# A change to a kernel

A Trainium2 kernel in raw Bass. Each change is traced through the code before it is run; then its result is given, and at the end why.

## The inputs

From the reference program:

~~~python
D_MODEL = 1024
BATCH = 1
SEQ = 1024
DEPTH = 1
GRID_W = 64
CTX_LEN = 256
N_MOD = 6
DIFF_HEADS = 4
DIFF_DH = 64
DIFF_VD = 2 * DIFF_DH
ATTN_WIDTH = DIFF_HEADS * DIFF_VD
HY_WIDTH = D_MODEL - ATTN_WIDTH
HY_ORDER = 2
HY_DIRS = 2
HY_EMB_DIM = 33
HY_BANDS = (HY_EMB_DIM - 1) // 2
HY_FILTER_ORDER = 64
HY_DECAY_TARGET = 1e-2
HY_FAST_DECAY_PCT = 0.3
HY_SLOW_DECAY_PCT = 1.5
Q_COLS = DIFF_HEADS * 2 * DIFF_DH
K_COLS = Q_COLS
V_COLS = ATTN_WIDTH
HY_COLS = (HY_ORDER + 1) * HY_WIDTH
IN_COLS = Q_COLS + K_COLS + V_COLS + HY_COLS
MIX_WIDTH = ATTN_WIDTH + HY_WIDTH
D_FF = 2816
SHORT_CONV = 3
ROPE_BASE = 10000.0
QBLOCK = 128
EPS = 1e-6
F32 = jnp.float32
CHUNK = 64
LEFT_CHUNKS = 8
HEAD_DIM = 64
N_HEADS_A = 8
N_HEADS_B = 8
WIDTH_A = N_HEADS_A * HEAD_DIM
WIDTH_B = N_HEADS_B * HEAD_DIM
MAX_REL = 128
N_REL = 2 * MAX_REL + 1
QUERY_BLOCK = 128
CONV_WIDTH = 3
IN_WIDTH = 3 * WIDTH_A + 3 * WIDTH_B + 2 * D_MODEL
_drawn_inputs = setup_inputs
def setup_inputs(seed=0):
    out = dict(first_inputs(seed))
    for name, value in second_inputs(seed + 1).items():
        if name != "x":
            out[name + "_2"] = value
    return out
def setup_inputs(seed=0):
    import zlib
    import numpy as np
    out = dict(_drawn_inputs(seed))
    spreads = {}
    factors = {'b_mod': 3.11,
     'norm_mix': 8.0,
     'norm_ffn': 8.0,
     'lam_q1': 8.0,
     'lam_k1': 8.0,
     'lam_q2': 5.138,
     'lam_k2': 22.221,
     'subln': 8.0,
     'hy_conv_b': 5.324,
     'hy_freq': 8.0,
     'hy_norm': 8.0,
     'ffn_conv_b': 8.0,
     'norm1_g_2': 5.795,
     'q_norm_g_2': 8.0,
     'k_norm_g_2': 8.0,
     'rel_bias_2': 6.343,
     'norm2_g_2': 3.804,
     'ffn_conv_b_2': 7.855}
    for name, (base, spread) in spreads.items():
        noise = np.random.default_rng([zlib.crc32(name.encode()), seed]).standard_normal(out[name].shape)
        drawn = base * np.exp(spread * noise) if base else spread * noise
        out[name] = __import__('jax').numpy.asarray(drawn.astype(out[name].dtype))
    for name, factor in factors.items():
        out[name] = (out[name] * factor).astype(out[name].dtype)
    return out
~~~

## The kernel

This version passes the check below. Parts that the changes do not touch are left out, as marked.

~~~python
from contextlib import ExitStack
import math
import numpy as np
import concourse.bass as bass
from concourse import mybir
F32 = mybir.dt.float32
F32R = mybir.dt.float32r
ALU = mybir.AluOpType
ACT = mybir.ActivationFunctionType
AX = mybir.AxisListType
DFF = 2816
NF = DFF // 128
# ... lines 13 to 21 left out
_o = 0
for _n, _c in SMALL:
    SOFF[_n] = _o
# ... lines 25 to 30 stand in the diff
    out = [("wmod", j) for j in range(8)]
    for o in range(2):
        for i in range(8):
# ... lines 34 to 41 left out
        out += [("wqkv", i), rest.pop(0)]
    for i in range(12):
        out += [("whyp", i), rest.pop(0)]
# ... lines 45 to 51 stand in the diff
        units(up, range(N_PRE))
        for i in range(NF):
            out.extend([(up, i, "first"), (up, NF + i, "rest" if i < N_PRE else "full")])
        for _ in range(2):
# ... lines 56 to 59 left out
    for _ in range(2):
# ... lines 61 to 67 left out
class Signal:
    def __init__(self, sem, by=1):
        self.sem, self.by, self.count, self.final, self.value = sem, by, 0, 0, {}
    def mark(self, *key):
        self.count += self.by
        assert self.final or key not in self.value, key
        assert not self.final or self.value[key] == self.count, key
        self.value[key] = self.count
        return self.sem, self.by
    def at(self, *key):
        assert not self.final or key in self.value, key
        return self.sem, self.value.get(key, self.by)
# ... lines 80 to 84 left out
    def then_inc(self, *a):
        return self
# ... lines 87 to 90 left out
class Engine:
    def __init__(self, x):
        self.x, self.seen = x, {}
    def wait_ge(self, sem, value):
        if self.seen.get(id(sem), 0) < value:
            self.seen[id(sem)] = value
            self.x.wait_ge(sem, value)
# ... lines 98 to 128 left out
class K:
    pass
class Pieces:
    def __init__(self, sched):
# ... lines 133 to 139 stand in the diff
            elif kind in PRODUCTS:
                for x in PRODUCTS[kind]:
                    self.add((j, x), pos, 1)
                    pos += 1
            self.last_of[j] = len(self.part) - 1
    def add(self, key, pos, n):
        self.index[key] = len(self.part)
        self.part.append(key)
        self.pos.append(pos)
        for h in range(n):
            self.held_by[pos + h] = key
    def before(self, p):
        n = 2 if self.part[p][1] is None else 1
        return [self.held_by[q - 2 * N_HL] for q in range(self.pos[p], self.pos[p] + n) if q - 2 * N_HL in self.held_by]
PRODUCTS = {"full": ("m1", "m6", "m5", "m7", "m2", "m3", "m4"), "rest": ("m6", "m5", "m7", "m3", "m4")}
def load_weights(k, e, upto):
# ... lines 156 to 163 stand in the diff
            elif before == "unit":
                e.wait_ge(*k.low.at(b, None))
            elif before == "first":
                e.wait_ge(*sums_of(k, b + 1).at(b + 1, "s4"))
                if (b + 1, "m2") in k.pieces.index:
# ... lines 169 to 184 stand in the diff
    e.wait_ge(*signal.at(j, "s1"))
    e.tensor_tensor(SX[:, 1, :], SX[:, 0, :], a[:, 0:512], ALU.subtract).then_inc(*signal.mark(j, "s2"))
    e.tensor_tensor(b[:, 0:512], a[:, 0:512], b[:, 0:512], ALU.subtract).then_inc(*signal.mark(j, "s3"))
    if before:
        e.wait_ge(*k.low.at(before, "m3"))
# ... lines 190 to 200 stand in the diff
    pos = k.pieces.pos[p]
    hl = k.HL[:, pos // 2 % N_HL]
    if k.pieces.part[p][1] is None:
        return hl[:, 0, :], hl[:, 1, :]
    return hl[:, 0, blk(pos % 2, 512)], hl[:, 1, blk(pos % 2, 512)]
def freed_by(k, p, done):
    return all(k.pieces.index[b] <= done for b in k.pieces.before(p))
def split_high(k, e, upto, done=None):
    if done is None:
        done = k.pieces.last_of.get(upto - 3, -1)
    last = k.pieces.last_of[min(upto, len(k.sched) - 1)]
    while k.next_high <= last:
        p = k.next_high
        j, x = k.pieces.part[p]
# ... lines 215 to 220 stand in the diff
            e.wait_ge(*k.used.get(b if b[1] else b[0], k.nothing))
        e.activation(part_slot(k, p)[0], src, ACT.Copy).then_inc(*k.high.mark(j, x))
def split_low(k, e, upto, done=None):
    if done is None:
        done = k.pieces.last_of.get(upto - 2, -1)
    last = k.pieces.last_of[min(upto, len(k.sched) - 1)]
    while k.next_low <= last:
        p = k.next_low
        j, x = k.pieces.part[p]
# ... lines 230 to 235 stand in the diff
def split_high_by(k, e, part):
    p = k.pieces.index[part]
    n = k.next_high
    while n < len(k.pieces.part) and freed_by(k, n, p):
        n += 1
    if n > k.next_high:
        split_high(k, e, k.pieces.part[n - 1][0], p)
def split_low_by(k, e, part):
    p = k.pieces.index[part]
    n = k.next_low
    while n < len(k.pieces.part) and freed_by(k, n, p):
        n += 1
    if n > k.next_low:
        split_low(k, e, k.pieces.part[n - 1][0], p)
def take(k, e, name, i):
    j = k.next_unit
# ... lines 252 to 260 stand in the diff
    return part_slot(k, k.pieces.index[j, x])
def mm3(e, out, lh, ll, rh, rl, first, last):
    e.matmul(out, lh, rh, start=first, stop=False)
# ... lines 264 to 276 left out
def table(k, n):
    return k.tables[n] if n < 16 else k.tables[15] + n - 15
def pe_start(k, e):
# ... lines 280 to 311 left out
    def mod(n):
        j, u, _ = take(k, e, "wmod", n)
# ... lines 314 to 319 left out
        k.used[j] = s.pe.at("mod", n)
# ... lines 321 to 328 left out
        part, ft = i // 4, i % 4
# ... lines 330 to 338 left out
        k.used[j] = s.pe.at("k", o, i)
# ... lines 340 to 450 left out
def dve_start(k, e):
# ... lines 452 to 466 left out
    e.tensor_tensor(lamb[:, 2:3], lamb[:, 1:2], lamb[:, 0:1], ALU.subtract).then_inc(*s.dve.mark("lam", 0))
    e.wait_ge(*s.dve.at("lam", 0))
    e.tensor_scalar(lamb[:, 3:4], lamb[:, 2:3], LAM_INIT, None, ALU.subtract).then_inc(*s.dve.mark("lam", 1))
    e.tensor_scalar(lamb[:, 4:5], k.sm("subln"), 1.0 - LAM_INIT, None, ALU.mult).then_inc(*s.dve.mark("subln"))
    a0, a1 = k.mlp_arg, k.mlp_turn
    for i in range(3):
# ... lines 473 to 477 left out
        e.tensor_scalar(a1, a1, MAG, None, ALU.subtract).then_inc(*s.dve.mark("arg", i, 2))
# ... lines 479 to 484 left out
    def low(o, mt):
        e.wait_ge(*s.act.at("hi", o, mt))
        e.tensor_tensor(H[:, 1, mt, :], k.eo[:, mt % 2, :], H[:, 0, mt, :].bitcast(F32), ALU.subtract).then_inc(*s.dve.mark("lo", o, mt))
    def filters(o, mt):
# ... lines 489 to 499 left out
        e.tensor_tensor(eo[:, 512:1024], hw[:, 0:512], hw[:, 512:1024], ALU.subtract).then_inc(*s.dve.mark("odd", o, mt))
# ... lines 501 to 573 left out
def sp_start(k, e):
    s, A = k.start, k.A
    e.dma_start(k.small[:, :], A["small"][:, :]).then_inc(*k.in_small.mark(0))
    e.dma_start(k.ident[:, :], A["ident"][:, :]).then_inc(*k.in_small.mark(1))
    e.dma_start(k.zf[:, :], A["zf"][:, :]).then_inc(*k.in_zf.mark(0))
    e.dma_start(k.w1[:, :], A["hy_w1"][:, :]).then_inc(*k.in_zf.mark(1))
    e.wait_ge(*s.dve.at("w23"))
    for a in range(2):
        for b in range(2):
            at = slice(64 * b, 64 * b + 64)
            e.dma_start(k.w23[at, 128 * a + 64 * b:128 * a + 64 * b + 64], A[f"hy_w{a + 2}"][:, :]).then_inc(*k.in_mlp.mark(2 + 2 * a + b))
    e.dma_start(k.fcol[:, :], A["fcol"][:, :]).then_inc(*k.in_filter.mark(0))
    e.dma_start(k.w4[0:64, :], A["hy_w4"][:, :]).then_inc(*k.in_filter.mark(1))
    e.dma_start(k.w4[64:128, :], A["hy_w4"][:, :]).then_inc(*k.in_filter.mark(2))
    e.dma_start(k.dl[:, :], A["deltas"][:, :]).then_inc(*k.in_filter.mark(3))
    e.dma_start(k.skip[:, :], A["skip"][:, :]).then_inc(*k.in_filter.mark(4))
    load_weights(k, e, 3)
    e.dma_start(k.xc0, A["ctxT"].rearrange("k p n -> p k n")).then_inc(*k.in_ctx.mark(0))
    for i in range(8):
        e.dma_start(k.X[:, i, :], A["xT"][i]).then_inc(*k.in_x[i].mark(0))
# ... lines 594 to 610 left out
def ev_free(k, e, key):
    before = k.slots_qkv[key][1]
    if before is None:
        return
    if before[0] == "rope" and before[2] == 1:
        e.wait_ge(*k.qkv.dve.at("radd", before[1]))
    else:
        e.wait_ge(*k.st_ev[k.slots_qkv[key][0]].at(*before))
def pe_qkv(k, e, free):
# ... lines 620 to 640 left out
    for u_ in range(4):
        j, uh, ul = take(k, e, "wqkv", 8 + u_)
        for i in range(8):
            for q in range(2):
                kt = 2 * u_ + q
                e.wait_ge(*s.dve.at("x_lo", kt, i // 4))
# ... lines 647 to 650 left out
        k.used[j] = s.pe.at("v", u_)
    for i in range(0, 8, 2):
        free[i], free[i + 1] = [s.dve.at("v", i)], [s.act.at("v", i)]
    for u_ in range(4):
        j, uh, ul = take(k, e, "wqkv", 8 + u_)
        for i in range(2):
            for q in range(2):
                kt = 2 * u_ + q
                e.wait_ge(*s.dve.at("c_lo", kt))
# ... lines 660 to 663 left out
        k.used[j] = s.pe.at("vc", u_)
# ... lines 665 to 683 left out
        k.used[j] = s.pe.at("qk", n)
# ... lines 685 to 705 left out
        k.used[j] = s.pe.at("hy", n)
# ... lines 707 to 724 left out
    unit = 32
# ... lines 726 to 758 left out
def dve_qkv(k, e):
# ... lines 760 to 762 left out
    def x_low(i, h):
        e.wait_ge(*s.act.at("x_hi", i, h))
        e.scalar_tensor_tensor(H[:, 1, i, blk(h, 512)], k.X[:, i, blk(h, 512)], k.modx[:, i:i + 1], H[:, 0, i, blk(h, 512)].bitcast(F32),
                               ALU.add, ALU.subtract).then_inc(*s.dve.mark("x_lo", i, h))
    def c_low(i):
        e.wait_ge(*s.act.at("c_hi", i))
        e.scalar_tensor_tensor(Hc[:, 1, i, :], k.xc[:, i, :], k.modc[:, i:i + 1], Hc[:, 0, i, :].bitcast(F32),
                               ALU.add, ALU.subtract).then_inc(*s.dve.mark("c_lo", i))
# ... lines 771 to 784 left out
    unit = 32
# ... lines 786 to 790 left out
        sl = k.slots_qkv["v", i // 2][0]
        e.tensor_copy(k.ev[:, sl, 0:512], PS[:, i, :]).then_inc(*s.dve.mark("v", i))
    def mod(n):
# ... lines 794 to 802 stand in the diff
            e.tensor_scalar(a, u, c, None, ALU.mult).then_inc(*s.dve.mark("mod", n))
        else:
            e.wait_ge(*s.dve.at("mod", n - 1))
            e.scalar_tensor_tensor(a, u, c, a, ALU.mult, ALU.add).then_inc(*s.dve.mark("mod", n))
        k.used[j] = s.dve.at("mod", n)
# ... lines 808 to 868 left out
def pool_qkv(k, e):
    s = k.qkv
    def store(key, dst, src):
        sl = k.slots_qkv[key][0]
        before = k.slots_qkv[key][1]
        if before and not (before[0] == "rope" and before[2] == 1):
            e.wait_ge(*k.st_ev[sl].at(*before))
# ... lines 876 to 914 left out
def sp_qkv(k, e):
    load_weights(k, e, 37)
    after(e, *k.start.every(), *k.st_ko)
    e.dma_start(k.xc, k.A["ctxT"].rearrange("k p n -> p k n")).then_inc(*k.in_ctx.mark(1))
    e.dma_start(k.rope[:, :, :], k.A["rope"][:, :, :]).then_inc(*k.in_rope.mark(0))
    e.dma_start(k.perm[:, :], k.A["perm"][:, :]).then_inc(*k.in_rope.mark(1))
# ... lines 921 to 926 left out
def pe_att1(k, e, free):
# ... lines 928 to 942 left out
    def turn(j, c):
# ... lines 944 to 948 left out
        x.then_inc(*s.pe.mark("turn", j, c))
        free[6] = [(s.dve if c else s.act).at("turn", j, c)]
    def values_of(g, kbs):
        if kbs[0] == 0:
            claim(7)
        for j in (2 * g, 2 * g + 1):
            for c in range(3):
                e.wait_ge(*(s.dve if c else s.act).at("turn", j, c))
# ... lines 957 to 992 left out
def act_att1(k, e):
# ... lines 994 to 998 left out
    def exponents(j, m):
        sj = j % 2
        if j >= 2:
            e.wait_ge(*(s.pe.at("turn", j - 2, 2) if m == 0 else s.dve.at("w", j - 2)))
# ... lines 1003 to 1005 left out
    def turn(j):
# ... lines 1007 to 1009 left out
        e.wait_ge(*s.pe.at("turn", j, 0))
        e.activation(k.WT1[:, g % 2, 0:4, blk(j % 2)], PS[:, 6, :].rearrange("p (k n) -> p k n", k=4), ACT.Copy).then_inc(*s.act.mark("turn", j, 0))
# ... lines 1012 to 1028 left out
    def high(g):
# ... lines 1030 to 1045 left out
def dve_att1(k, e):
# ... lines 1047 to 1065 left out
    def turn(j, c):
# ... lines 1067 to 1070 left out
        e.wait_ge(*s.pe.at("turn", j, c))
        e.tensor_copy(k.WT1[:, g % 2, 4 * c:4 * c + n, blk(j % 2)], PS[:, 6, 0:128 * n].rearrange("p (k n) -> p k n", k=n)).then_inc(*s.dve.mark("turn", j, c))
    def squares_of(g):
        at = blk(g, 2)
# ... lines 1075 to 1080 left out
    for j in range(36):
# ... lines 1082 to 1086 left out
        if j < 32:
            turn(j, 1)
            turn(j, 2)
        if pair_at(j, 2) is not None:
            squares_of(pair_at(j, 2))
def pool_att1(k, e):
    s, fac, O, H = k.att1, k.fac1, k.O1t, k.H
    after(e, *k.qkv.every())
    e.memset(k.power1[:, :], -0.5).then_inc(*s.pool.mark("power"))
    e.wait_ge(*s.pool.at("power"))
    for g in range(17):
        if g and g % 4 == 0 and g < 12:
            load_head(k, e, g // 4 + 1)
        if g < 16:
            at = blk(g, 2)
            e.wait_ge(*s.dve.at("ss", g))
            e.tensor_tensor(fac[:, 1, at], fac[:, 3, at], k.power1[:, :], ALU.pow).then_inc(*s.pool.mark("r", g))
        if g:
# ... lines 1105 to 1108 left out
            e.tensor_tensor(H[:, 1, (g - 1) // 4, at], o, H[:, 0, (g - 1) // 4, at].bitcast(F32), ALU.subtract).then_inc(*s.pool.mark("o_lo", g - 1))
def mirror_slot(k, c):
    return k.tp[:, c, :] if c < 2 else k.kt[:, c - 2, :]
def pe_hyena(k, e, free):
# ... lines 1113 to 1116 left out
    for o in range(2):
        for c, banks in [(0, range(6)), (1, range(6)), (2, range(6)), (0, (6, 7)), (1, (6, 7)), (2, (6, 7)), (3, range(8))]:
            e.wait_ge(*s.dve.at("plus", o, c))
            e.wait_ge(*(s.pool.at("minus", 0, c) if o == 0 and c < 3 else s.dve.at("minus", o, c)))
            for b in banks:
                claim(b)
                x = e.transpose(PS[:, b, blk(c)], mirror_slot(k, c)[:, blk(b)], k.ident[:, :])
                if c == 3:
                    x.then_inc(*s.pe.mark("turn", o, 3, b))
            if c < 3 and banks[-1] == 7:
                x.then_inc(*s.pe.mark("turn", o, c))
        for b in range(8):
            free[b] = [s.dve.at("p_lo", o, b)]
        for ft in range(8):
# ... lines 1131 to 1138 left out
            x.then_inc(*s.pe.mark("fwd", o, ft))
            k.used[j] = s.pe.at("fwd", o, ft)
            free[b] = free[b + 1] = [s.dve.at("kx", o, ft, 3)]
        whole = 5 + o
        for ft in range(whole):
# ... lines 1144 to 1154 left out
        for c in range(4):
# ... lines 1156 to 1158 left out
            for ft, pm in order:
# ... lines 1160 to 1163 left out
                _, uh, ul = held[ft]
# ... lines 1165 to 1171 left out
def act_hyena(k, e):
    s, PS, H, QR = k.hyena, k.PS, k.H, k.QR
    after(e, *k.att1.every())
    unit = k.unit_hyena
    for o in range(2):
        for b in range(8):
            pm, st = b // 4, b % 4
            if o:
                e.wait_ge(*s.pe.at("inv", 0, 3))
            e.wait_ge(*s.pe.at("turn", o, 3, b))
            e.activation(H[:, 0, 4 + st, blk(pm, 512)], PS[:, b, :], ACT.Copy).then_inc(*s.act.mark("p_hi", o, b))
# ... lines 1183 to 1190 stand in the diff
                split_high(k, e, unit + 3)
            unit += 1
        def square(c):
# ... lines 1194 to 1198 left out
            e.activation(k.tp[:, min(c, 1), :], k.z[:, c, :], ACT.Square).then_inc(*s.act.mark("sq", c))
# ... lines 1200 to 1215 left out
def dve_hyena(k, e):
    s, PS, H, QR = k.hyena, k.PS, k.H, k.QR
    z, tp, kt = k.z, k.tp, k.kt
    after(e, *k.att1.every())
    unit = k.unit_hyena
    def mirrored(o, c):
        a, m, t = z[:, c, 0:512], z[:, c, 1023:511:-1], mirror_slot(k, c)
        e.tensor_tensor(t[:, 0:512], a, m, ALU.add).then_inc(*s.dve.mark("plus", o, c))
        if o or c == 3:
            e.tensor_tensor(t[:, 512:1024], a, m, ALU.subtract).then_inc(*s.dve.mark("minus", o, c))
# ... lines 1226 to 1228 left out
    for o in range(2):
        for b in range(8):
            pm, st = b // 4, b % 4
            e.wait_ge(*s.act.at("p_hi", o, b))
            e.tensor_tensor(H[:, 1, 4 + st, blk(pm, 512)], PS[:, b, :], H[:, 0, 4 + st, blk(pm, 512)].bitcast(F32),
                            ALU.subtract).then_inc(*s.dve.mark("p_lo", o, b))
        def q_low(ft):
            e.wait_ge(*s.act.at("q_hi", o, ft))
            e.tensor_tensor(QR[:, 1, ft, :], tp[:, ft % 2, :], QR[:, 0, ft, :].bitcast(F32), ALU.subtract).then_inc(*s.dve.mark("q_lo", o, ft))
        for ft in range(8):
# ... lines 1239 to 1241 left out
            U, V = PS[:, b, :], PS[:, b + 1, :]
            kr, ki = kt[:, q, 0:512], kt[:, q, 512:1024]
            e.wait_ge(*s.pe.at("fwd", o, ft))
# ... lines 1245 to 1247 left out
                e.wait_ge(*s.dve.at("q_lo", o, ft - 2))
            e.tensor_tensor(tp[:, q, 0:512], U, kr, ALU.mult).then_inc(*s.dve.mark("kx", o, ft, 0))
            e.tensor_tensor(tp[:, q, 512:1024], V, kr, ALU.mult).then_inc(*s.dve.mark("kx", o, ft, 1))
# ... lines 1251 to 1257 stand in the diff
        for ft in range(8):
            if ft < 6 + o:
                split_low(k, e, unit + 2)
            unit += 1
        for c in range(4):
# ... lines 1263 to 1266 left out
            e.tensor_tensor(z[:, c, 1023:511:-1], a, b_, ALU.subtract).then_inc(*s.dve.mark("y", o, c, 1))
# ... lines 1268 to 1273 left out
            elif c > 1:
# ... lines 1275 to 1277 left out
                e.tensor_tensor(tp[:, 0, :], tp[:, 0, :], tp[:, 1, :], ALU.add).then_inc(*s.dve.mark("sum", c - 1))
# ... lines 1279 to 1281 left out
    e.tensor_tensor(tp[:, 0, :], tp[:, 0, :], tp[:, 1, :], ALU.add).then_inc(*s.dve.mark("sum", 3))
# ... lines 1283 to 1287 left out
    for h in range(2):
        for c in range(5):
# ... lines 1290 to 1293 left out
            if c in (1, 3):
                e.wait_ge(*s.act.at("hi", h, c - 1))
                e.tensor_tensor(H[:, 1, 3 + c, blk(h, 512)], z[:, c - 1, blk(h, 512)], H[:, 0, 3 + c, blk(h, 512)].bitcast(F32),
                                ALU.subtract).then_inc(*s.dve.mark("lo", h, c - 1))
def pool_hyena(k, e):
    s = k.hyena
    z, tp, kt, H = k.z, k.tp, k.kt, k.H
# ... lines 1301 to 1323 stand in the diff
    for h in range(2):
        for c in (1, 3):
            e.wait_ge(*s.act.at("hi", h, c))
            e.wait_ge(*s.dve.at("out", h, c))
# ... lines 1328 to 1334 stand in the diff
    e.wait_ge(*k.att1.pe.at("turn", 31, 2))
    for c in range(4):
        e.dma_start(k.z[:, c, :], k.d_hy[c]).then_inc(*k.in_z[c].mark(0))
class Half:
    def __init__(self, s, units, x_src, gate, tok, begun, first, gcol, shcol):
# ... lines 1340 to 1343 left out
        self.unit = [n for n, _ in both] + list(range(3, 13))
    def starts(self, t):
        return self.unit[t] not in self.unit[:t]
    def ends(self, t):
        return self.unit[t] not in self.unit[t + 1:]
# ... lines 1349 to 1418 left out
def act_halves(k, e, O):
    s, H = O.s, k.H
    for t, (n, h) in enumerate(O.seq):
# ... lines 1422 to 1428 left out
        if t >= 12:
            for i in (2 * (t - 12), 2 * (t - 12) + 1):
                e.wait_ge(*s.dve.at("o", i, 0))
                e.wait_ge(*s.pe.at("out", 10))
                high(e, O, i, H[:, 0, i, 0:512], res(k, i, 0)).then_inc(*s.act.mark("hi", i, 0))
def high(e, O, i, to, x):
    if O.shcol is None:
        return e.activation(to, x, ACT.Copy)
    return e.activation(to, x, ACT.Identity, bias=O.shcol(i))
# ... lines 1438 to 1452 left out
def dve_halves(k, e, O):
    s, PS, H = O.s, k.PS, k.H
    if O.shcol is not None:
        e.tensor_tensor(k.gsc[:, 32:36], k.modx[:, 28:32], k.modx[:, 24:28], ALU.subtract).then_inc(*s.dve.mark("shifts"))
    def low(i):
        e.wait_ge(*s.act.at("hi", i, 0))
        less(e, O, i, H[:, 1, i, 0:512], res(k, i, 0), H[:, 0, i, 0:512].bitcast(F32)).then_inc(*s.dve.mark("lo", i, 0))
    for t, (n, h) in enumerate(O.seq):
# ... lines 1461 to 1474 left out
        if n:
            a = k.acc2[:, h, :]
            e.wait_ge(*(s.dve.at("acc", h, n - 1) if n > 1 else s.act.at("sq", O.seq.index((0, h)))))
# ... lines 1478 to 1522 left out
def dve_block(k, e, O, q):
# ... lines 1524 to 1528 left out
    e.tensor_tensor(plain(k, "t1", q), res(k, q, 1), res(k, q, 0), ALU.subtract).then_inc(*s.dve.mark("t1", q))
# ... lines 1530 to 1533 left out
def dve_block_low(k, e, O, x, q):
# ... lines 1535 to 1537 left out
    e.tensor_tensor(lo, plain(k, x, q), hi.bitcast(F32), ALU.subtract).then_inc(*s.dve.mark("lo", x, q))
def act_block_rest(k, e, O, x, q):
    s = O.s
    if x == "b22":
        e.wait_ge(*s.dve.at("o", 4 + q, 1))
        high(e, O, 4 + q, block(k, x, q)[0], res(k, 4 + q, 1)).then_inc(*s.act.mark("hi", x, q))
# ... lines 1544 to 1546 left out
def dve_block_rest(k, e, O, x, q):
# ... lines 1548 to 1553 left out
    elif x == "t3":
        e.wait_ge(*s.dve.at("lo", "b22", q))
        if O.shcol is None:
            e.tensor_tensor(plain(k, x, q), b22, b12, ALU.subtract).then_inc(*s.dve.mark("t3", q))
        else:
            e.scalar_tensor_tensor(plain(k, x, q), b22, k.gsc[:, 32 + q:33 + q], b12, ALU.add, ALU.subtract).then_inc(*s.dve.mark("t3", q))
# ... lines 1560 to 1602 left out
        k.used[j] = s.pe.at("m2", i)
# ... lines 1604 to 1621 left out
def act_up(k, e, F):
    s, PS, O = F.s, k.PS, F.O
    cw, cb = SOFF["ffn_conv_w" + F.sfx], SOFF["ffn_conv_b" + F.sfx]
    def first_sum(i):
        e.wait_ge(*s.pe.at("m1", i))
        if i > N_PRE:
            e.wait_ge(*s.dve.at("c11", i - 1))
        e.activation(s1_of(k, i), PS[:, up_bank("m1", i), :], ACT.Copy).then_inc(*s.act.mark("s1", i))
# ... lines 1630 to 1701 left out
def dve_up(k, e, F):
# ... lines 1703 to 1738 left out
    def left_first(i):
        e.wait_ge(*s.act.at("s1", i))
        e.wait_ge(*s.pe.at("m2", i))
# ... lines 1742 to 1744 left out
        e.tensor_tensor(k.rows[:, 0, 0:512], PS[:, up_bank("m2", i), :], s1_of(k, i), ALU.add).then_inc(*s.dve.mark("c11", i))
# ... lines 1746 to 1780 left out
    for i in range(NF):
# ... lines 1782 to 1808 left out
        e.wait_ge(*s.pe.at("m3", i))
        e.tensor_tensor(rows[:, 0, 512:1024], PS[:, up_bank("m3", i), :], u4, ALU.add).then_inc(*s.dve.mark("c12", i))
        by(i, "m3")
        e.wait_ge(*s.pe.at("m4", i))
        e.tensor_tensor(rows[:, 1, 0:512], PS[:, up_bank("m4", i), :], u2, ALU.add).then_inc(*s.dve.mark("c21", i))
# ... lines 1814 to 1845 left out
def hs_low(k, e, F, n):
    s = F.s
    e.wait_ge(*s.act.at("hs", n))
    e.tensor_tensor(k.hs2[:, n % 3, 1, :], hidden(k, n), k.hs2[:, n % 3, 0, :].bitcast(F32), ALU.subtract).then_inc(*s.dve.mark("hs", n))
# ... lines 1850 to 1870 left out
        k.used[j] = s.pe.at("hs", n)
# ... lines 1872 to 1878 left out
    for j, _, _, _ in held:
        k.used[j] = s.pe.at("down", 1, 7)
# ... lines 1881 to 1925 left out
def pool_down(k, e, F):
# ... lines 1927 to 1929 left out
    for hf in range(2):
        for a in range(2):
            e.wait_ge(*s.pe.at("m4", NF - 1))
# ... lines 1933 to 2008 left out
def mid_low(k, e, i, h):
    e.wait_ge(*k.mid.act.at("hi", i, h))
    e.tensor_tensor(k.H[:, 1, i, blk(h, 512)], res(k, i, h), k.H[:, 0, i, blk(h, 512)].bitcast(F32), ALU.subtract).then_inc(*k.mid.dve.mark("lo", i, h))
# ... lines 2012 to 2016 left out
def dve_mid_sums(k, e, q):
# ... lines 2018 to 2024 left out
    e.tensor_tensor(mid_plain(k, "t1", q), b12, b11, ALU.subtract).then_inc(*s.dve.mark("t1", q))
    e.wait_ge(*s.dve.at("t1", q))
    e.tensor_tensor(mid_plain(k, "t2", q), b22, mid_plain(k, "t1", q), ALU.subtract).then_inc(*s.dve.mark("t2", q))
    e.wait_ge(*s.dve.at("t2", q))
    e.tensor_tensor(mid_plain(k, "t3", q), b22, b12, ALU.subtract).then_inc(*s.dve.mark("t3", q))
    e.tensor_tensor(mid_plain(k, "t4", q), b21, mid_plain(k, "t2", q), ALU.subtract).then_inc(*s.dve.mark("t4", q))
# ... lines 2031 to 2035 left out
def dve_mid_sum_low(k, e, x, q):
# ... lines 2037 to 2041 left out
    e.tensor_tensor(lo, mid_plain(k, x, q), hi.bitcast(F32), ALU.subtract).then_inc(*s.dve.mark("lo", x, q))
def v_bank(h, vs, i):
    return ORDER[4 * vs + i % 4] if h == 0 else 4 * vs + i % 4
def pe_values(k, e, F, h, free):
    s, PS, H = k.proj2, k.PS, k.H
    for vs in range(2):
        for u_ in range(4):
            j, uh, ul = take(k, e, "proj2", 32 + 4 * vs + u_)
            for i in range(4 * h, 4 * h + 4):
                b = v_bank(h, vs, i)
                for q in range(2):
                    kt = 2 * u_ + q
                    e.wait_ge(*k.mid.dve.at("lo", kt, h))
# ... lines 2055 to 2188 left out
def ev2_free(k, e, key):
    before = k.slots_proj2[key][1]
    if before is not None:
        e.wait_ge(*k.st_ev[k.slots_proj2[before][0]].at("proj2", *before))
def store_ev2(k, e, key, dst, src):
    sl, before = k.slots_proj2[key]
    if before is not None:
        e.wait_ge(*k.st_ev[sl].at("proj2", *before))
# ... lines 2197 to 2243 left out
def act_proj2(k, e):
# ... lines 2245 to 2261 left out
    for i in range(NP2):
        if i:
            finish(i - 1)
        e.wait_ge(*s.pe.at("m1", i))
        if i:
            e.wait_ge(*s.dve.at("c11", i - 1))
        e.activation(k.s1p[:, :], k.PS[:, p2_bank("m1", i), :], ACT.Copy).then_inc(*s.act.mark("s1", i))
# ... lines 2269 to 2283 left out
def dve_proj2(k, e):
# ... lines 2285 to 2297 left out
    for i, (n0, n1) in enumerate(P2):
# ... lines 2299 to 2327 left out
        e.wait_ge(*s.pe.at("m2", i))
        ev2_free(k, e, ("n", n0))
        e.tensor_tensor(a[:, 0:512], PS[:, p2_bank("m2", i), :], s1, ALU.add).then_inc(*s.dve.mark("c11", i))
# ... lines 2331 to 2333 left out
        e.wait_ge(*s.pe.at("m3", i))
        e.tensor_tensor(a[:, 512:1024], PS[:, p2_bank("m3", i), :], u4, ALU.add).then_inc(*s.dve.mark("c12", i))
# ... lines 2336 to 2344 left out
        e.wait_ge(*s.pe.at("m4", i))
        e.tensor_tensor(b[:, 0:512], PS[:, p2_bank("m4", i), :], u2, ALU.add).then_inc(*s.dve.mark("c21", i))
# ... lines 2347 to 2352 left out
    at = k.in_pair[s]
# ... lines 2354 to 2420 left out
def load_bias(k, e, p):
    h = slice(2 * p, 2 * p + 2)
    e.dma_start(k.B[:, h, :], k.A["bias2"][h].rearrange("h p n -> p h n")).then_inc(*k.in_bias[p].mark(p))
# ... lines 2424 to 2428 left out
def sp_proj2(k, e):
# ... lines 2430 to 2432 left out
    e.dma_start(k.mask2[:, :], k.A["mask2"][:, :]).then_inc(*k.in_mask.mark(0))
# ... lines 2434 to 2442 left out
def slot(u, hh):
# ... lines 2444 to 2452 left out
        m, unit = span(br, t)[1] // 128, []
# ... lines 2454 to 2468 left out
def slot_free(k, e, u, hh):
    j = 2 * u + hh - NS
    if j >= 0:
        e.wait_ge(*k.att2.pe.at("turn", j // 2, len(k.turns_att2[j // 2]) - 1))
# ... lines 2473 to 2477 left out
def pe_att2(k, e, free):
# ... lines 2479 to 2485 left out
        pn, g, at = 4 * br + p, u // 2, score_at(u)
# ... lines 2487 to 2503 left out
    def turn(u, xs):
        br, p, t = UNITS[u]
        for x in xs:
# ... lines 2507 to 2515 left out
            y.then_inc(*s.pe.mark("turn", u, x))
# ... lines 2517 to 2555 left out
def act_att2(k, e):
# ... lines 2557 to 2574 left out
    def turn(u, xs):
        for x in xs:
            if x < len(k.turns_att2[u]) and k.turns_att2[u][x][4] == "act":
# ... lines 2578 to 2582 left out
                e.wait_ge(*s.pe.at("turn", u, x))
                e.activation(to, src, ACT.Copy).then_inc(*s.act.mark("turn", u, x))
# ... lines 2585 to 2589 left out
    def high(g):
# ... lines 2591 to 2621 left out
def dve_att2(k, e):
    s, PS, H = k.att2, k.PS, k.H
    st, E, B = k.st2, k.E2, k.B
    e.wait_ge(*k.proj2.pe.at("m4", NP2 - 1))
# ... lines 2626 to 2652 left out
    def turn(u, xs):
        for x in xs:
            if x < len(k.turns_att2[u]) and k.turns_att2[u][x][4] == "dve":
# ... lines 2656 to 2658 left out
                e.wait_ge(*s.pe.at("turn", u, x))
                e.tensor_copy(to, src).then_inc(*s.dve.mark("turn", u, x))
# ... lines 2661 to 2663 left out
    def low(g):
        br, p, t = UNITS[2 * g]
        at = blk(t // 2, 256)
        src = k.Rb2[:, :] if br == 0 else PS[:, 6 + g % 2, 0:256]
        e.wait_ge(*s.act.at("o_hi", g))
        e.tensor_tensor(H[:, 1, 4 * br + p, at], src, H[:, 0, 4 * br + p, at].bitcast(F32), ALU.subtract).then_inc(*s.dve.mark("o_lo", g))
# ... lines 2670 to 2736 left out
        k.used[j] = s.pe.at("br", n, 1)
# ... lines 2738 to 2747 left out
def dve_branch(k, e):
    s, H = k.branch, k.H
    after(e, *k.att2.every())
    def low(n):
        if n % 3 != 2:
            e.wait_ge(*s.act.at("hi", n))
            e.tensor_tensor(H[:, 1, n, :], k.mixed[:, n, :], H[:, 0, n, :].bitcast(F32), ALU.subtract).then_inc(*s.dve.mark("lo", n))
# ... lines 2755 to 2765 left out
def pool_branch(k, e):
# ... lines 2767 to 2781 left out
    for n in (2, 5):
        e.wait_ge(*s.act.at("hi", n))
        e.tensor_tensor(H[:, 1, n, :], k.mixed[:, n, :], H[:, 0, n, :].bitcast(F32), ALU.subtract).then_inc(*s.pool.mark("lo", n))
# ... lines 2785 to 2855 left out
def build(nc, A, OUT):
    with ExitStack() as ctx:
        k = K()
        k.A, k.OUT = A, OUT
# ... lines 2860 to 2865 left out
        k.high, k.low = Signal(sem("weights_high")), Signal(sem("weights_low"))
        k.sums, k.sums_dve = Signal(sem("weights_sums")), Signal(sem("weights_sums_dve"))
        landed = []
        def dma(name):
# ... lines 2870 to 2875 stand in the diff
        k.in_rope, k.in_mask, k.in_bias = dma("in_rope"), dma("in_mask"), [dma(f"in_bias{i}") for i in range(4)]
        k.st_ko = [dma(f"st_ko{i}") for i in range(4)]
        k.st_ev = [dma(f"st_ev{i}") for i in range(6)]
        k.in_head = [dma(f"in_head{i}") for i in range(2)]
        k.in_z = [dma(f"in_z{i}") for i in range(4)]
        k.in_zg = [dma(f"in_zg{i}") for i in range(4)]
        k.in_kt = [dma(f"in_kt{i}") for i in range(2)]
        k.in_pair = [dma(f"in_pair{i}") for i in range(2)]
        k.in_q = [dma(f"in_q{i}") for i in range(2)]
        k.in_gate = [dma(f"in_gate{i}") for i in range(4)]
        k.st_out, k.in_res2 = dma("st_out"), dma("in_res2")
        k.st_rq, k.in_rq = dma("st_rq"), [dma(f"in_rq{i}") for i in range(2)]
        k.in_xs, k.st_xs = [dma(f"in_xs{i}") for i in range(2)], [dma(f"st_xs{i}") for i in range(2)]
        k.in_xt, k.st_res = [dma(f"in_xt{i}") for i in range(4)], [dma(f"st_res{i}") for i in range(2)]
        k.st_hid, k.in_hid = [dma(f"st_hid{i}") for i in range(KEEP)], [dma(f"in_hid{i}") for i in range(N_HALF)]
        k.nothing = (k.low.sem, 1)
        base = -(-nc.sbuf_base // 64) * 64
        place = [base]
        def keep(name, shape, dt=F32):
            t = nc.alloc_sbuf_tensor_at(name, shape, dt, offset=place[0])
            place[0] += -(-4 * math.prod(shape[1:]) // 32) * 32
# ... lines 2897 to 2902 stand in the diff
        k.ident, k.ones, k.pick = keep("ident", [128, 128]), keep("ones", [128, 128]), keep("pick", [128, 8])
        k.modx, k.modc, k.gsc = keep("modx", [128, 48]), keep("modc", [128, 16]), keep("gsc", [128, 40])
        k.lamb, k.csl, k.sg, k.lt = keep("lamb", [128, 8]), keep("csl", [128, 8, 2]), keep("sgc", [128, 16]), keep("lt", [64, 2])
        rest = base - (base - place[0]) // 512 * 512
        def stage(at, *tensors):
            out = []
            for name, shape, dt in tensors:
                out.append(nc.alloc_sbuf_tensor_at(name, shape, dt, offset=rest + at))
# ... lines 2911 to 2931 left out
        k.QR, k.tp = stage(0, ("QR", [128, 2, 8, 1024], F32R), ("tp", [128, 2, 1024], F32))
        k.z, k.kt, k.rh = stage(74752, ("z", [128, 4, 1024], F32), ("kt", [128, 2, 1024], F32), ("rh", [4, 256], F32))
        k.HT, = stage(0, ("HT", [128, 3, 2, 4, 512], F32R))
        k.HTf, k.SX, k.s1, k.u2, k.u4, k.rows, k.cv2, k.hs2, k.hid2 = stage(
            0, ("HTf", [128, 3, 2, 4, 512], F32), ("SX", [128, 3, 512], F32), ("s1", [128, 512], F32), ("u2", [128, 512], F32),
            ("u4", [128, 512], F32), ("rows", [128, 2, 1024], F32), ("cvr", [128, 1024], F32), ("hsr", [128, 3, 2, 512], F32R),
            ("hidr", [128, KEEP, 1024], F32))
# ... lines 2939 to 2957 left out
        def scr(name, shape):
            return nc.dram_tensor(name, shape, F32, kind="Internal").ap()
        k.two, k.sm = two, sm
        k.d_K, k.d_q, k.d_k = scr("scr_K", [16, 128, 1024]), scr("scr_q", [4, 128, 1024]), scr("scr_k", [4, 128, 1280])
        k.d_v, k.d_hy, k.d_x = scr("scr_v", [10, 128, 512]), scr("scr_hy", [12, 128, 1024]), scr("scr_x", [8, 128, 1024])
        k.d_res, k.d_hid = scr("scr_res", [8, 128, 1024]), scr("scr_hid", [NF - KEEP, 128, 1024])
        k.d_qk2, k.d_v2, k.d_g = scr("scr_qk2", [16, 128, 1024]), scr("scr_v2", [2, 8, 128, 512]), scr("scr_g", [16, 128, 1024])
# ... lines 2965 to 2970 stand in the diff
        k.unit_hyena, k.unit_proj2, k.unit_branch = names.index("dfwd"), names.index("proj2"), names.index("br")
        k.pairs_start, k.pairs_qkv, k.slots_qkv = pairs_start(), pairs_qkv(), slots_qkv()
# ... lines 2973 to 2979 left out
        k.O1 = Half(k.out1, "wout", A["xT"], lambda n: k.modx[:, 16 + n:17 + n], at_qkv, 3, names.index("wout"),
# ... lines 2981 to 2983 left out
        k.F2 = Up(k.ffn2, "up2", "down2", True, None, k.O2, names.index("up2"))
        signals = [x for s in stages for x in (s.pe, s.act, s.dve, s.pool)] + [k.high, k.low, k.sums, k.sums_dve] + landed
        def programs(pe, act, dve, pool, sp):
            k.next_load = k.next_high = k.next_low = k.next_unit = 0
            k.used = {}
# ... lines 2989 to 2992 left out
            sp_program(k, sp)
            for s in signals:
# ... lines 2995 to 3000 stand in the diff
    K["ident"] = np.eye(128, dtype=f32)
    b = np.zeros((128, 128), f32)
    b[:64, :64] = 1
    b[64:, 64:] = 1
    K["bones"] = b
    K["mask2"] = np.where(np.arange(128)[None, :] < np.arange(128)[:, None], 0.0, -1e30).astype(f32)
# ... lines 3007 to 3011 left out
    for p in range(128):
        d = p % 64
        pos = row if d < 32 else col
# ... lines 3015 to 3050 left out
    fwd = np.zeros((8, 128, 1024), f32)
    inv_ = np.zeros((8, 128, 1024), f32)
    for ft in range(8):
        c = slice(ft * 128, (ft + 1) * 128)
        for st in range(4):
            r = slice(st * 128, (st + 1) * 128)
            fwd[ft, :, st * 128:(st + 1) * 128] = Am[r, c]
# ... lines 3058 to 3064 stand in the diff
    out = {}
    def cols(v, n):
# ... lines 3067 to 3073 left out
    out["small"] = np.ascontiguousarray(np.concatenate(cols_, 1))
    out["skip"] = np.ascontiguousarray(g["hy_skip"][0].reshape(1, 1024))
# ... lines 3076 to 3107 left out
def kernel(**inputs):
# ... lines 3109 to 3112 left out
    A, feed = {}, {}
    for n, a in arrays.items():
        A[n] = nc.dram_tensor(f"in_{n}", a.shape, mybir.dt.from_np(a.dtype), kind="ExternalInput").ap()
# ... lines 3116 to 3121 left out
~~~

## The check

Each version is built for the chip and then run in the instruction-level simulator with its race detector on. The run must end, and the outputs must be finite and agree with the reference within bounds. A version can fail by a data race, a semaphore race, a deadlock, NaN or inf, wrong values, a read of memory that it has not written, or a refusal by the build. The simulator fills memory that was never written with NaN and refuses most reads of bytes that still belong to an earlier tile. The race detector takes semaphore waits and drains, with what follows from them, as order. Queue order serves between TensorE's matmuls and transposes, except in the row-tile case below; on another engine it does not order a compute instruction's write after an earlier compute instruction's read, whatever the distance. It also counts as data races, when nothing orders them, two engines on one PSUM bank and 32-partition quadrant, reads included; two matmuls from different row tiles of one tiling mode into one bank and quadrant; and two Pool instructions in which different Q7 cores both read or both write the same 16 partitions, the cores being counted from each operand's start partition. A wait on an engine's compute instruction covers its earlier compute instructions. Most reads of SBUF or PSUM bytes last written under another tensor's name are refused, padding included.

## Change 1, to the kernel above

~~~diff
--- before.py
+++ after.py
@@ -25,6 +25,7 @@
     _o += _c
 NSMALL = _o
 WHOLE = ("wmod", "wmodr")
+TABLES = ("dfwd", "dinv")
 N_RAW = 4
 N_HL = 3
 def schedule():
@@ -45,7 +46,7 @@
     out += rest
     for _ in range(2):
         out += [("dfwd", i) for i in range(8)] + [("dinv", i) for i in range(8)]
-    out = [(name, i, "whole" if name in WHOLE else "unit") for name, i in out]
+    out = [(name, i, "whole" if name in WHOLE else "table" if name in TABLES else "unit") for name, i in out]
     def units(name, order):
         out.extend((name, i, "unit") for i in order)
     def ffn(up, down):
@@ -133,7 +134,7 @@
         self.part, self.index, self.pos, self.held_by, self.last_of = [], {}, [], {}, {}
         pos = 0
         for j, (name, i, kind) in enumerate(sched):
-            if kind == "unit":
+            if kind in ("unit", "table"):
                 pos += pos % 2
                 self.add((j, None), pos, 2)
                 pos += 2
@@ -156,8 +157,16 @@
     while k.next_load < min(upto + 1, len(k.sched)):
         j = k.next_load
         name, i, kind = k.sched[j]
-        if j >= N_RAW:
-            b = j - N_RAW
+        k.next_load += 1
+        if kind == "table":
+            p = k.pieces.index[j, None]
+            slot = k.pieces.pos[p] // 2 % N_HL
+            for b in k.pieces.before(p):
+                e.wait_ge(*k.used.get(b if b[1] else b[0], k.nothing))
+            e.dma_start(k.HLf[:, slot], k.A["w_" + name][i]).then_inc(*k.in_table[slot].mark(j))
+            continue
+        b = k.slot_before[j]
+        if b is not None:
             before = k.sched[b][2]
             if before == "whole":
                 e.wait_ge(*k.used.get(b, k.nothing))
@@ -169,16 +178,15 @@
                     e.wait_ge(*k.low.at(b + 1, "m2"))
             else:
                 e.wait_ge(*k.low.at(b, "m4"))
-        e.dma_start(k.RAW[:, j % N_RAW, :], k.A["w_" + name][i]).then_inc(*k.raw[j % N_RAW].mark(j))
-        k.next_load += 1
+        e.dma_start(k.RAW[:, k.slot[j], :], k.A["w_" + name][i]).then_inc(*k.raw[k.slot[j]].mark(j))
 def sums_of(k, j):
     return k.sums_dve if j in (*k.F1.pair[:2], *k.F2.pair[:2]) else k.sums
 def pair_sums(k, e, j):
     signal = sums_of(k, j)
-    a, b, SX = k.RAW[:, (j - 1) % N_RAW, :], k.RAW[:, j % N_RAW, :], k.SX
+    a, b, SX = k.RAW[:, k.slot[j - 1], :], k.RAW[:, k.slot[j], :], k.SX
     before = j - 2 if k.sched[j - 2][2] in PRODUCTS else None
-    e.wait_ge(*k.raw[(j - 1) % N_RAW].at(j - 1))
-    e.wait_ge(*k.raw[j % N_RAW].at(j))
+    e.wait_ge(*k.raw[k.slot[j - 1]].at(j - 1))
+    e.wait_ge(*k.raw[k.slot[j]].at(j))
     if before:
         e.wait_ge(*k.low.at(before, "m5"))
     e.tensor_tensor(SX[:, 0, :], b[:, 0:512], b[:, 512:1024], ALU.add).then_inc(*signal.mark(j, "s1"))
@@ -190,11 +198,12 @@
     e.wait_ge(*signal.at(j, "s2"))
     e.tensor_tensor(SX[:, 2, :], a[:, 512:1024], SX[:, 1, :], ALU.subtract).then_inc(*signal.mark(j, "s4"))
 def part_source(k, j, x):
-    a, b = k.RAW[:, (j - 1) % N_RAW, :], k.RAW[:, j % N_RAW, :]
+    b = k.RAW[:, k.slot[j], :]
     if x is None:
-        return b, k.raw[j % N_RAW].at(j)
-    return {"m1": (a[:, 0:512], k.raw[(j - 1) % N_RAW].at(j - 1)), "m2": (a[:, 512:1024], k.raw[(j - 1) % N_RAW].at(j - 1)),
-            "m3": (k.SX[:, 2, :], sums_of(k, j).at(j, "s4")), "m4": (b[:, 512:1024], k.raw[j % N_RAW].at(j)),
+        return b, k.raw[k.slot[j]].at(j)
+    a = k.RAW[:, k.slot[j - 1], :]
+    return {"m1": (a[:, 0:512], k.raw[k.slot[j - 1]].at(j - 1)), "m2": (a[:, 512:1024], k.raw[k.slot[j - 1]].at(j - 1)),
+            "m3": (k.SX[:, 2, :], sums_of(k, j).at(j, "s4")), "m4": (b[:, 512:1024], k.raw[k.slot[j]].at(j)),
             "m5": (k.SX[:, 0, :], sums_of(k, j).at(j, "s1")), "m6": (k.SX[:, 1, :], sums_of(k, j).at(j, "s2")),
             "m7": (b[:, 0:512], sums_of(k, j).at(j, "s3"))}[x]
 def part_slot(k, p):
@@ -215,6 +224,8 @@
         if x is not None and not freed_by(k, p, done):
             return
         k.next_high += 1
+        if k.sched[j][2] == "table":
+            continue
         src, there = part_source(k, j, x)
         e.wait_ge(*there)
         for b in k.pieces.before(p):
@@ -230,6 +241,8 @@
         if x is not None and not freed_by(k, p, done):
             return
         k.next_low += 1
+        if k.sched[j][2] == "table":
+            continue
         hi, lo = part_slot(k, p)
         e.wait_ge(*k.high.at(j, x))
         e.tensor_tensor(lo, part_source(k, j, x)[0], hi.bitcast(F32), ALU.subtract).then_inc(*k.low.mark(j, x))
@@ -252,9 +265,10 @@
     assert k.sched[j][0:2] == (name, i), (j, k.sched[j], name, i)
     k.next_unit += 1
     if k.sched[j][2] == "whole":
-        e.wait_ge(*k.raw[j % N_RAW].at(j))
-        return j, k.RAW[:, j % N_RAW, :], None
-    e.wait_ge(*k.low.at(j, None))
+        e.wait_ge(*k.raw[k.slot[j]].at(j))
+        return j, k.RAW[:, k.slot[j], :], None
+    p = k.pieces.index[j, None]
+    e.wait_ge(*(k.in_table[k.pieces.pos[p] // 2 % N_HL].at(j) if k.sched[j][2] == "table" else k.low.at(j, None)))
     return j, *part_slot(k, k.pieces.index[j, None])
 def take_part(k, e, j, x):
     e.wait_ge(*k.low.at(j, x))
@@ -794,9 +808,9 @@
         j = k.first_rest[n]
         gr, q = n // 8, n % 8
         a = k.macc[gr % 2]
-        u = k.RAW[:, j % N_RAW, :]
+        u = k.RAW[:, k.slot[j], :]
         c = k.csl[:, q, 0:1]
-        e.wait_ge(*k.raw[j % N_RAW].at(j))
+        e.wait_ge(*k.raw[k.slot[j]].at(j))
         if q == 0:
             if gr >= 2:
                 e.wait_ge(*s.pe.at("mod", gr - 2))
@@ -1183,8 +1197,7 @@
         for ft in range(8):
             split_high(k, e, unit + 3)
             unit += 1
-            e.wait_ge(*s.pool.at("q", o, ft, 0))
-            e.wait_ge(*s.pool.at("q", o, ft, 1))
+            e.wait_ge(*s.dve.at("q", o, ft))
             e.activation(QR[:, 0, ft, :], k.tp[:, ft % 2, :], ACT.Copy).then_inc(*s.act.mark("q_hi", o, ft))
         for ft in range(8):
             if ft < 5 + o:
@@ -1251,7 +1264,9 @@
             e.wait_ge(*s.dve.at("kx", o, ft, 1))
             e.tensor_tensor(kr, V, ki, ALU.mult).then_inc(*s.dve.mark("kx", o, ft, 2))
             e.wait_ge(*s.dve.at("kx", o, ft, 2))
-            e.tensor_tensor(ki, U, ki, ALU.mult).then_inc(*s.dve.mark("kx", o, ft, 3))
+            e.scalar_tensor_tensor(ki, U, -1.0, ki, ALU.mult, ALU.mult).then_inc(*s.dve.mark("kx", o, ft, 3))
+            e.wait_ge(*s.dve.at("kx", o, ft, 3))
+            e.tensor_tensor(tp[:, q, :], tp[:, q, :], kt[:, q, :], ALU.add).then_inc(*s.dve.mark("q", o, ft))
             if ft:
                 q_low(ft - 1)
         q_low(7)
@@ -1301,23 +1316,15 @@
     after(e, *k.att1.every())
     def load_k(o, ft):
         q = ft % 2
-        e.wait_ge(*(s.pool.at("q", o, ft - 2, 1) if ft >= 2 else s.pe.at("turn", o, 2) if ft == 0 else s.pe.at("turn", o, 3, 7)))
+        e.wait_ge(*(s.dve.at("q", o, ft - 2) if ft >= 2 else s.pe.at("turn", o, 2) if ft == 0 else s.pe.at("turn", o, 3, 7)))
         e.dma_start(kt[:, q, :], k.d_K[8 * o + ft]).then_inc(*k.in_kt[q].mark("k", o, ft))
     for c in range(3):
         e.wait_ge(*k.in_z[c].at(0))
         e.tensor_tensor(mirror_slot(k, c)[:, 512:1024], z[:, c, 0:512], z[:, c, 1023:511:-1], ALU.subtract).then_inc(*s.pool.mark("minus", 0, c))
     for o in range(2):
         load_k(o, 0)
-        for ft in range(8):
-            q = ft % 2
-            if ft < 7:
-                load_k(o, ft + 1)
-            kr, ki = kt[:, q, 0:512], kt[:, q, 512:1024]
-            a, c_ = tp[:, q, 0:512], tp[:, q, 512:1024]
-            e.wait_ge(*s.dve.at("kx", o, ft, 2))
-            e.tensor_tensor(a, a, kr, ALU.add).then_inc(*s.pool.mark("q", o, ft, 0))
-            e.wait_ge(*s.dve.at("kx", o, ft, 3))
-            e.tensor_tensor(c_, c_, ki, ALU.subtract).then_inc(*s.pool.mark("q", o, ft, 1))
+        for ft in range(1, 8):
+            load_k(o, ft)
         e.wait_ge(*s.pe.at("fwd", o, 7))
         for c in range(4):
             e.dma_start(k.Hf[:, 0, 4 + c, :], k.d_hy[4 + 4 * o + c]).then_inc(*k.in_zg[c].mark(o))
@@ -1328,7 +1335,7 @@
             e.tensor_tensor(H[:, 1, 4 + c, blk(h, 512)], z[:, c, blk(h, 512)], H[:, 0, 4 + c, blk(h, 512)].bitcast(F32),
                             ALU.subtract).then_inc(*s.pool.mark("lo", h, c))
 def sp_hyena(k, e):
-    load_weights(k, e, k.unit_hyena + 3)
+    load_weights(k, e, k.unit_hyena + 2)
     for n in range(4):
         e.wait_ge(*k.st_ev[k.slots_qkv["hy", n][0]].at("hy", n))
     after(e, *k.qkv.every())
@@ -2870,6 +2877,7 @@
             landed.append(Signal(sem(name), 16))
             return landed[-1]
         k.raw = [dma(f"raw{i}") for i in range(N_RAW)]
+        k.in_table = [dma(f"in_table{i}") for i in range(N_HL)]
         k.in_small, k.in_mlp, k.in_filter, k.in_ctx = dma("in_small"), dma("in_mlp"), dma("in_filter"), dma("in_ctx")
         k.in_zf = dma("in_zf")
         k.in_x = [dma(f"in_x{i}") for i in range(8)]
@@ -2897,6 +2905,7 @@
             return t
         k.Hf = nc.alloc_sbuf_tensor_at("Hf", [128, 2, 8, 1024], F32, offset=place[0])
         k.H = keep("H", [128, 2, 8, 1024], F32R)
+        k.HLf = nc.alloc_sbuf_tensor_at("HLf", [128, N_HL, 2, 1024], F32, offset=place[0])
         k.HL = keep("HL", [128, N_HL, 2, 1024], F32R)
         k.RAW = keep("RAW", [128, N_RAW, 1024])
         k.small = keep("small", [128, NSMALL])
@@ -2965,6 +2974,9 @@
         k.d_rq = scr("scr_rq", [4, 32, 128])
         k.sched = schedule()
         k.pieces = Pieces(k.sched)
+        loads = [j for j, (_, _, kind) in enumerate(k.sched) if kind != "table"]
+        k.slot = {j: n % N_RAW for n, j in enumerate(loads)}
+        k.slot_before = {j: loads[n - N_RAW] if n >= N_RAW else None for n, j in enumerate(loads)}
         names = [name for name, _, _ in k.sched]
         k.tables = [j for j, name in enumerate(names) if name in ("fcos", "fsin")]
         k.first_rest = [j for j, name in enumerate(names) if name == "wmodr"]
@@ -2995,6 +3007,12 @@
                 s.counted()
         programs(Tensor(Dry()), Scalar(Dry()), Vector(Dry()), Gpsimd(Dry()), Sync(Dry()))
         programs(Tensor(nc.tensor), Scalar(nc.scalar), Vector(nc.vector), Gpsimd(nc.gpsimd), Sync(nc.sync))
+def parts(table):
+    def rounded(x):
+        u = x.view(np.uint32)
+        return ((u + np.uint32(0x7FF) + ((u >> np.uint32(12)) & np.uint32(1))) & np.uint32(0xFFFFF000)).view(np.float32)
+    high = rounded(table)
+    return np.ascontiguousarray(np.stack([high, rounded(table - high)], 2))
 def constants():
     f64, f32 = np.float64, np.float32
     K = {}
@@ -3058,7 +3076,7 @@
             fwd[ft, :, 512 + st * 128:512 + (st + 1) * 128] = Bm[r, c]
         inv_[ft, :, 0:512] = Am[:, c].T
         inv_[ft, :, 512:1024] = Bm[:, c].T
-    K["w_dfwd"], K["w_dinv"] = fwd, inv_
+    K["w_dfwd"], K["w_dinv"] = parts(fwd), parts(inv_)
     return K
 def layout(x):
     g = {k: np.asarray(v) for k, v in x.items()}
~~~

### Trace

1. The hunks, in order.
   - `TABLES` is added, and dfwd/dinv get kind "table".
   - `Pieces` gives a table a two-half HL position, as for a unit.
   - `load_weights` sends a table straight into `k.HLf[:, slot]` on `in_table[slot]`. The other loads use `k.slot` and `k.slot_before` in RAW.
   - `pair_sums`, `part_source`, and `mod` in `dve_qkv` use `k.slot`.
   - `split_high` and `split_low` skip tables.
   - `take` waits on `in_table` for a table.
   - In the hyena stage, the combination in tp/kt moves from Pool to DVE as "q", with a negated kx 3. ACT and `load_k` wait on DVE's "q", and Pool's `ft` loop only loads kt.
   - `sp_hyena` preloads to +2 where it had +3.
   - `in_table` holds 3 semaphores, and `HLf` is a second tensor at HL's offset.
   - `slot` and `slot_before` are built.
   - `parts()` splits the tables on the host.

2. Shapes of the table data. `fwd` is (8,128,1024), and `np.stack([high, low], 2)` gives (8,128,2,1024), so item i is [128,2,1024]. `k.HLf[:, slot]` of [128,3,2,1024] is also [128,2,1024], half 0 high and half 1 low, the order `part_slot` returns. Both sides are F32, so the Sync-issued DMA does not cast; the Trainium skill's DMA page allows a cast only from GpSimd and says a float32r destination always casts. Rounding adds 0x7FF plus the tie bit and clears 12 bits, leaving 11 stored mantissa bits. The low half carries the remainder, also rounded. Values agree.

3. Slot numbers. HL position p gives slot `pos // 2 % 3`. `load_weights`, `take` and `part_slot` all compute it from the same `pos`. For tables t, t+1, t+2, t+3 from slot s, the slots are s, s+1, s+2, s, and `before(p)` names the piece 2*N_HL = 6 half positions earlier. Before t+3 is issued the loader waits on `k.used` of t. PE is passed first to `programs`, so `used` is filled when SP's code runs. For an earlier unit, PE's use follows `low`, which follows `high`, so both writers and the DVE reader are covered. No overwrite is left loose.

4. Can two in-flight DMAs share an `in_table` semaphore? The second into a slot waits for PE's use of the first, and PE waited for the full 16 of the first in `take`. Each increment is therefore separated.

5. RAW slots. `loads` leaves out the tables, and n % 4 numbers the rest. Load n waits on its `slot_before`, by kind: `used` for whole, `low.at(b, None)` for unit. A pair's halves j-1 and j are both non-table and adjacent in `loads`, so the "first" branch with `b + 1` still names its partner. Since b is never a table, no skipped `low` mark is asked for. `part_source` now evaluates `k.slot[j - 1]` only when x is not None, so a unit just after a table raises no KeyError.

6. Does SP deadlock? With +2, tables 0, 1 and 2 of the hyena stage need the three last HL users before it, which are earlier than hyena. With +3 the load would wait for dfwd 0's use, which depends on the `in_z` DMAs issued later on the same SP stream. The reduced number avoids that. Later table loads are issued in left-out code of the next stages. At the tail, ACT's `split_high` for o=1, ft=5 reaches the unit after dinv 7. Its raw load follows dinv 7's load, which waits for dinv 4's use, and PE reaches that once `q_lo` is done. No cycle shows in the printed lines.

7. The DVE arithmetic, for ft=0, q=0. tp holds U*kr and V*kr (kx 0, 1). After a wait on kx 1, kr becomes V*ki, followed by a wait on kx 2. Then ki becomes (U*-1)*ki, followed by a wait on kx 3. The add over 1024 columns gives U*kr+V*ki and V*kr-U*ki, as the Pool pair did. Each `scalar_tensor_tensor` has one PSUM tensor, and the add has only SBUF tensors. Legal and correct.

8. tp and kt reuse, for ft=2. `q_lo(ft-2)` is waited on before tp[0] is overwritten, and `q_low` waited on ACT's `q_hi`, so the ACT read is covered. `load_k(o, 2)` waits on DVE "q" of 0, the last reader of kt[0]. For ft=7 the wait is on "q" of 5. For ft=0 and 1 it still waits on the PE turns. ACT's wait on DVE "q" replaces both Pool waits. PE frees its banks on kx 3, the last PSUM reader. All ordered.

9. Who writes the HL bytes before PE reads them, and under which name? For a table, `split_high` and `split_low` both `continue`, so neither ACT nor DVE writes `k.HL`. The only writer is `e.dma_start(k.HLf[:, slot], ...)`, into the tensor allocated as "HLf". `take` ends with `return j, *part_slot(k, ...)`, and `part_slot` slices `hl = k.HL[:, pos // 2 % N_HL]`, the tensor named "HL". Thus dfwd 0's first matmul reads, as HL, bytes last written as HLf.

10. Does anything close step 9? "HLf" and "HL" are two allocations at one offset, not a `bitcast` of one tensor. The check refuses most reads of bytes last written under another tensor's name, and no copy or rewrite under HL stands between `in_table` and the matmul. The wait orders the access but does not change the owner. The existing Hf gives no cover: its printed use is the gate DMA, and its readers are in left-out lines. The read occurs on every schedule, at the first forward transform. The reverse direction is harmless: later units are rewritten under HL by ACT and DVE before being read.

11. Weighing. Ordering, slot arithmetic, semaphore counts and the hyena algebra close. The ownership mismatch of HLf and HL does not close and is met deterministically at dfwd 0. The forecast is a refused read of bytes belonging to another tensor. The residual doubt is whether the simulator treats these two overlaid tensors as distinct owners, which the stated check says it does.

Verdict before the run: it reads memory that it has not written, or goes out of bounds (chance of passing: 21 in 100).

### Result

The version read memory that it had not written, or went out of bounds.

~~~text
RuntimeError: Attempt to read data for sbuf tensor HL_52 (id: 9) accessed memory that's potentially conflicting with
  - HLf_51 (line 2908, 
~~~

## Trying a fix

Steps 9 and 10 found this: the message, which is cut, names `HL_52` as read and `HLf_51` as conflicting. The dfwd and dinv bytes must land under `HL`. That destination is `F32R`, so the DMA casts and must come from GpSimd.

~~~diff
--- before.py
+++ after.py
@@ -160,9 +160,4 @@
         k.next_load += 1
         if kind == "table":
-            p = k.pieces.index[j, None]
-            slot = k.pieces.pos[p] // 2 % N_HL
-            for b in k.pieces.before(p):
-                e.wait_ge(*k.used.get(b if b[1] else b[0], k.nothing))
-            e.dma_start(k.HLf[:, slot], k.A["w_" + name][i]).then_inc(*k.in_table[slot].mark(j))
             continue
         b = k.slot_before[j]
@@ -180,4 +175,15 @@
                 e.wait_ge(*k.low.at(b, "m4"))
         e.dma_start(k.RAW[:, k.slot[j], :], k.A["w_" + name][i]).then_inc(*k.raw[k.slot[j]].mark(j))
+def load_tables(k, e, upto):
+    while k.next_table <= upto:
+        j = k.next_table
+        name, i, kind = k.sched[j]
+        assert kind == "table", (j, name)
+        k.next_table += 1
+        p = k.pieces.index[j, None]
+        slot = k.pieces.pos[p] // 2 % N_HL
+        for b in k.pieces.before(p):
+            e.wait_ge(*k.used.get(b if b[1] else b[0], k.nothing))
+        e.dma_start(k.HL[:, slot], k.A["w_" + name][i]).then_inc(*k.in_table[slot].mark(j))
 def sums_of(k, j):
     return k.sums_dve if j in (*k.F1.pair[:2], *k.F2.pair[:2]) else k.sums
@@ -1323,10 +1329,14 @@
         e.tensor_tensor(mirror_slot(k, c)[:, 512:1024], z[:, c, 0:512], z[:, c, 1023:511:-1], ALU.subtract).then_inc(*s.pool.mark("minus", 0, c))
     for o in range(2):
+        first = k.unit_hyena + 16 * o
+        load_tables(k, e, first + 2)
         load_k(o, 0)
         for ft in range(1, 8):
+            load_tables(k, e, first + ft + 1)
             load_k(o, ft)
         e.wait_ge(*s.pe.at("fwd", o, 7))
         for c in range(4):
             e.dma_start(k.Hf[:, 0, 4 + c, :], k.d_hy[4 + 4 * o + c]).then_inc(*k.in_zg[c].mark(o))
+        load_tables(k, e, first + 15)
     for h in range(2):
         for c in (1, 3):
@@ -2906,5 +2916,4 @@
         k.Hf = nc.alloc_sbuf_tensor_at("Hf", [128, 2, 8, 1024], F32, offset=place[0])
         k.H = keep("H", [128, 2, 8, 1024], F32R)
-        k.HLf = nc.alloc_sbuf_tensor_at("HLf", [128, N_HL, 2, 1024], F32, offset=place[0])
         k.HL = keep("HL", [128, N_HL, 2, 1024], F32R)
         k.RAW = keep("RAW", [128, N_RAW, 1024])
@@ -2998,4 +3007,5 @@
         def programs(pe, act, dve, pool, sp):
             k.next_load = k.next_high = k.next_low = k.next_unit = 0
+            k.next_table = k.unit_hyena
             k.used = {}
             pe_program(k, pe)
~~~

Writer and reader now share the name `HL`, and the destination has the dtype that PE reads. Each Pool load waits for PE's use three tables back; before `load_k(o, ft)` that wait is no later than the "q" wait, so no cycle shows. The new risks are the casting DMA itself, SP running ahead into the next stage once it skips tables, and uses recorded in left-out inverse lines. These weigh moderately. Chance of passing: 66 in 100.

The patched version passed the check.

The run confirms the patched build and order; it was not run on a chip. The patch cures the ownership fault and keeps the direct table loads. It gives up an overlap: dfwd 0 to 2 now wait in `pool_hyena` behind `after(e, *k.att1.every())` and three subtractions. "Three tables back" is false for these three: `before(p)` names earlier non-table units. That SP might run ahead rests on left-out lines.

## Why change 1 failed

The deciding rule comes from the check: most reads of bytes last written under one tensor's name are refused under another's, this matmul's among them, even at the same address and after a full wait. Before the change, `split_high` and `split_low` wrote both halves of a table through `part_slot`, so writer and reader shared one name.

On a chip the two names cover the same bytes, `in_table` orders the DMA before the matmul, and `parts` has already rounded the data by clearing 12 bits. By the code only the checker objects to this aliasing; not run on a chip.

The trace in hindsight. The forecast was right, and steps 9 and 10 decided it. Step 6 rested on left-out code for the later table loads, and step 3 on the order in which `programs` runs the engines. The kernel's listing leaves out all of those calls but `sp_program(k, sp)`; the context of the patch prints `pe_program(k, pe)` right after `k.used = {}`, which bears step 3 out. The result settles step 11's residual doubt: the simulator does treat the two overlaid tensors as distinct owners. The refused read does not test the later hyena arithmetic or the absence of a deadlock in the failing version. The patched version keeps the DVE "q" arithmetic and passes with it; its table loads run on Pool, so it does not show that SP's order of loads would have ended.

To carry over. When a change lets a DMA fill a buffer that compute used to write, compare the tensor name of the new writer with the reader's. If the alias exists to avoid an F32 to F32R cast, check which queue may issue the DMA to the real name.
